# A change to a kernel

A Trainium2 kernel in Tile. Each change is traced through the code before it is run; then its result is given, and at the end why.

## The inputs

From the reference program:

~~~python
D_MODEL = 2048
BATCH = 1
SEQ = 256
DEPTH = 2
N_MIXERS = 2
N_MLSTM = (DEPTH + 1) // 2
N_GDN = DEPTH // 2
CHUNK = 64
EPS = 1e-6
ML_H = 4
ML_DV = D_MODEL // ML_H
ML_DQK = ML_DV // 2
GATE_SOFTCAP = 15.0
GK_H = 16
GV_H = 32
GD_K = 128
GD_V = 128
CONV_K = 4
MEM_LEN = 256
XA_H = 4
XA_DH = 128
D_FF = 4 * D_MODEL
ML_SPLITS = np.cumsum([ML_H * ML_DQK, ML_H * ML_DQK, ML_H * ML_DV, ML_H * ML_DV, ML_H]).tolist()
ML_IN = 2 * ML_H * ML_DQK + 2 * ML_H * ML_DV + 2 * ML_H
GDN_QKV = 2 * GK_H * GD_K + GV_H * GD_V
GDN_SPLITS = np.cumsum([GDN_QKV, GV_H * GD_V, GV_H]).tolist()
GDN_IN = GDN_QKV + GV_H * GD_V + 2 * GV_H
kernel_name = "hybrid_mlstm_gdn_memxattn_sandwich"
_drawn_inputs = setup_inputs
def setup_inputs(seed: int = 0) -> dict:
    key = jax.random.key(seed)
    ks = jax.random.split(key, 24)
    f32 = jnp.float32
    def nrm(k, shape, fan_in):
        return jax.random.normal(k, shape, f32) * (fan_in ** -0.5)
    def gain(k, shape):
        return 1.0 + 0.02 * jax.random.normal(k, shape, f32)
    dt = jnp.exp(jax.random.uniform(ks[20], (N_GDN, GV_H), f32) * (math.log(0.1) - math.log(0.001)) + math.log(0.001))
    return {
        "x": jax.random.normal(ks[0], (BATCH, SEQ, D_MODEL), f32),
        "mem": jax.random.normal(ks[1], (BATCH, MEM_LEN, D_MODEL), f32),
        "norm_g": gain(ks[2], (DEPTH, 6, D_MODEL)),
        "mem_norm_g": gain(ks[3], (D_MODEL,)),
        "w_mem_kv": nrm(ks[4], (D_MODEL, 2 * XA_H * XA_DH), D_MODEL),
        "w_xq": nrm(ks[5], (DEPTH, D_MODEL, XA_H * XA_DH), D_MODEL),
        "w_xo": nrm(ks[6], (DEPTH, XA_H * XA_DH, D_MODEL), XA_H * XA_DH),
        "w_up": nrm(ks[7], (DEPTH, D_MODEL, D_FF), D_MODEL),
        "w_down": nrm(ks[8], (DEPTH, D_FF, D_MODEL), D_FF),
        "mlstm_w_in": nrm(ks[9], (N_MLSTM, D_MODEL, ML_IN), D_MODEL),
        "mlstm_b_gates": jnp.concatenate([0.1 * jax.random.normal(ks[10], (N_MLSTM, ML_H), f32),
                                          3.0 + 3.0 * jax.random.uniform(ks[11], (N_MLSTM, ML_H), f32)], axis=-1),
        "mlstm_head_g": gain(ks[12], (N_MLSTM, ML_H * ML_DV)),
        "mlstm_w_out": nrm(ks[13], (N_MLSTM, ML_H * ML_DV, D_MODEL), ML_H * ML_DV),
        "gdn_w_in": nrm(ks[14], (N_GDN, D_MODEL, GDN_IN), D_MODEL),
        "gdn_conv_w": nrm(ks[15], (N_GDN, CONV_K, GDN_QKV), CONV_K),
        "gdn_a_log": jnp.log(jax.random.uniform(ks[16], (N_GDN, GV_H), f32, 1.0, 16.0)),
        "gdn_dt_bias": dt + jnp.log(-jnp.expm1(-dt)),
        "gdn_norm_g": gain(ks[17], (N_GDN, GD_V)),
        "gdn_w_out": nrm(ks[18], (N_GDN, GV_H * GD_V, D_MODEL), GV_H * GD_V),
    }
def setup_inputs(seed=0):
    import zlib
    import numpy as np
    out = dict(_drawn_inputs(seed))
    spreads = {}
    factors = {}
    for name, (base, spread) in spreads.items():
        noise = np.random.default_rng([zlib.crc32(name.encode()), seed]).standard_normal(out[name].shape)
        drawn = base * np.exp(spread * noise) if base else spread * noise
        out[name] = __import__('jax').numpy.asarray(drawn.astype(out[name].dtype))
    for name, factor in factors.items():
        out[name] = (out[name] * factor).astype(out[name].dtype)
    return out
~~~

## The kernel

This version passes the check below. Parts that the changes do not touch are left out, as marked.

~~~python
from contextlib import ExitStack
import concourse.bass as bass
from concourse import mybir
from concourse.masks import make_identity
from concourse._compat import with_exitstack
F32 = mybir.dt.float32
F32R = mybir.dt.float32r
AF = mybir.ActivationFunctionType
ALU = mybir.AluOpType
AX = mybir.AxisListType
PSUM = bass.MemoryType.PSUM
P = 128
T = 256
D = 2048
KB = D // P
UK = 4
UN = 512
EPS = 1e-6
ML_H, ML_DQK, ML_DV = 4, 256, 512
CAP = 15.0
GV_H, GK_H = 32, 16
GDN_QKV, GDN_Z = 8192, 4096
XA_H, XA_DH = 4, 128
D_FF = 8192
NQ = 8
FQ = D_FF // NQ
FK = FQ // P
FULL = (1, 2, 3, 4, 5)
URGENT = 200
COL_MEM, COL_HEAD, COL_GDN, COL_CONV = 192, 208, 224, 256
SOLVE_FROM = 6
class Weights:
    def __init__(self, tc, ctx, ahead, bufs):
        self.nc, self.tc = tc.nc, tc
        self.raw = ctx.enter_context(tc.tile_pool(name="wraw", bufs=bufs[0]))
        self.hi = ctx.enter_context(tc.tile_pool(name="whi", bufs=bufs[1]))
        self.lo = ctx.enter_context(tc.tile_pool(name="wlo", bufs=bufs[2]))
        self.plan, self.ready, self.ahead, self.done, self.taken = [], [], ahead, 0, 0
        self.first, self.splits, self.n_pair = 0, None, 0
    def add(self, key, w, k0, kn, n0, nn, tall=False):
        kk, un = (kn, P) if tall else (UK * P, UN)
        for n in range(n0, n0 + nn, un):
            w_n = min(un, n0 + nn - n)
            for k in range(k0, k0 + kn, kk):
                self.plan.append((key, w[k : min(k + kk, k0 + kn), n : n + w_n], None))
    def add_pair(self, key, w, k0, n0, parts, whole):
        src = w[k0 : k0 + 2 * P, n0 : n0 + 2 * UN]
        self.plan += [(key, src, (part, whole)) for part in parts]
    def begin_pair(self, key, src, part, whole):
        nc, i = self.nc, self.done
        nf = 4 if part else 3
        if part == 0:
            self.n_pair += 1
            if whole:
                raw = self.rawp.tile([P, UK, UN], F32, tag=f"xs{self.n_pair % 2}", name=f"rawp{i}")
                rows_ = [raw[:, 0:2, :], raw[:, 2:4, :]]
            else:
                rows_ = [self.raw.tile([P, 2, UN], F32, tag="raw", name=f"raw{i}_{r}") for r in range(2)]
# ... lines 59 to 61 left out
        (rows_, raw), sums = self.rows, self.sums
        hi, lo = [], []
        def split():
            ht = self.hi.tile([P, UK, UN], F32R, tag="hi", name=f"hi{i}")
            lt = self.lo.tile([P, UK, UN], F32R, tag="lo", name=f"lo{i}")
# ... lines 67 to 76 left out
            t = self.tsum.tile([P, UK, UN], F32, tag="tsum", name=f"tsum{i}")
# ... lines 78 to 93 left out
    def begin(self, place=None):
# ... lines 95 to 103 left out
        hi, lo, tiles, halves = [], [], [], []
        def take_tiles():
            if place:
                for j in range(kb):
                    for to, t in zip((hi, lo), place(j)):
                        to.append(t)
                return
            tiles.append(self.hi.tile([P, kb, un], F32R, tag="hi", name=f"hi{i}"))
            tiles.append(self.lo.tile([P, kb, un], F32R, tag="lo", name=f"lo{i}"))
            for to, t in zip((hi, lo), tiles):
                to += [t[:, j, :] for j in range(kb)]
        hb = kb // 2
        for k0 in range(0, kb, hb):
            raw = self.raw.tile([P, hb, un], F32, tag="raw", name=f"raw{i}_{k0}")
# ... lines 118 to 142 left out
    def prefetch(self, n):
        while self.done < min(len(self.plan), self.taken + n):
            for half in self.begin():
                with self.tc.high_priority(offset=self.first):
                    ins = half()
                if self.splits is not None and ins:
                    self.splits.append(ins[1])
    def take(self, key, ahead=None):
        self.prefetch(ahead or self.ahead)
        k, hi, lo, kb, n = self.ready[self.taken]
        assert k == key, (k, key)
        self.ready[self.taken] = None
        self.taken += 1
        return hi, lo, kb, n
@with_exitstack
def trunk(ctx: ExitStack, tc, x, mem, norm_g, mem_norm_g, w_mem_kv, w_xq, w_xo, w_up, w_down,
# ... lines 159 to 161 left out
    V, S, G, PE = nc.vector, nc.scalar, nc.gpsimd, nc.tensor
    const = ctx.enter_context(tc.tile_pool(name="const", bufs=1))
    ws = Weights(tc, ctx, ahead=3, bufs=(4, 3, 3))
    ws.rawp = const
    acts = ctx.enter_context(tc.tile_pool(name="acts", bufs=1))
    tmp = ctx.enter_context(tc.tile_pool(name="tmp", bufs=2))
    small = ctx.enter_context(tc.tile_pool(name="small", bufs=2))
    ps = ctx.enter_context(tc.tile_pool(name="ps", bufs=1, space=PSUM))
# ... lines 170 to 205 left out
    ident = const.tile([P, P], F32, name="ident")
    make_identity(nc, ident)
    ones = const.tile([P, P], F32, name="ones")
    G.memset(ones, 1.0)
    warm = const.tile([P, 1], F32, name="warm")
    eps_t = const.tile([P, 1], F32, name="eps_t")
    G.memset(eps_t, EPS)
    def mask(m, op, mult):
        G.memset(m, 1.0)
        G.affine_select(out=m, in_=m, compare_op=op, fill=0.0, base=0, pattern=[[mult, P]], channel_multiplier=-mult)
        return m
    masks, tri_gt = const.tile([P, 2, P], F32, name="masks"), const.tile([P, P], F32, name="tri_gt")
    tri_lt, tri_le = mask(masks[:, 0, :], ALU.is_gt, 1), mask(masks[:, 1, :], ALU.is_ge, 1)
    mask(tri_gt, ALU.is_gt, -1)
    def behind(ins, *others):
        for o in others:
            tc.add_manual_dep(ins.ins, o.ins.name, mybir.DependencyInfo(
                mybir.DependencyClass.NoSync, mybir.DependencyReason.DATA), reason="issue order")
    cols = const.tile([P, 512], F32, name="cols")
    rows = acts.tile([P, 4, P], F32, tag="h15", name="rows")
    mrows = small.tile([KB, P], F32, tag="mrows", bufs=1, name="mrows")
# ... lines 227 to 229 left out
    bg = const.tile([P, 8], F32, name="bg")
    d_ = nc.scalar.dma_start(mrows, mem_norm_g.rearrange("(k p) -> k p", p=P))
    warmed = S.sqrt(warm, ones[:, 0:1])
    behind(warmed, d_)
    def gain(l, s, kb):
        c = (l * 6 + s) * 16 + kb
        return cols[:, c : c + 1]
    def psum(name):
        return ps.tile([P, 512], F32, tag="ps", bufs=3, name=name)
    def acc(name):
        return ps.tile([P, 512], F32, tag="acc", bufs=5, name=name)
    def t256(name, bufs=4):
        return tmp.tile([P, T], F32, tag="t256", bufs=bufs, name=name)
    def feed(tok, c, h, gains, then=None, every=False):
        banks = [psum(f"ltp{kb}") for kb in range(c * 4, c * 4 + 4, 2)]
        for t in range(2):
# ... lines 246 to 249 left out
        for kb, p_ in zip(range(c * 4, c * 4 + 4, 2), banks):
            if then:
                then.pop(0)(v)
            for j in range(2):
                a, v = split_into(h[kb + j], p_[:, j * T : (j + 1) * T], gains(kb + j))
                avs.append((a, v))
        return avs if every else (a, v)
    class Rms:
        def __init__(self, name, n=4):
            self.ss, self.name, self.n = small.tile([P, 2, n], F32, tag=f"ss{n}{name}", name="ss" + name), name, n
        def add(self, src, t, c):
            if self.n == 4:
                junk = tmp.tile([P, 512], F32, tag="pair", bufs=3, name="junk")
            else:
                junk = acts.tile([P, 1024], F32, tag="y0", name="junk")
            return S.activation(junk, src, AF.Square, accum_out=self.ss[:, t, c : c + 1])
        def sums(self):
            r = small.tile([P, 2], F32, tag="s" + self.name, name="s" + self.name)
            V.tensor_reduce(r, self.ss, AX.X, ALU.add)
            return r
        def rstd(self):
            r = self.sums()
            rsqrt(r, r, 1.0 / D, eps_t)
            return r
    def split_into(dst, src, scale=None):
        if scale is None:
            a = S.copy(dst[:, 0:T], src)
            return a, V.tensor_tensor(dst[:, T:], src, dst[:, 0:T], ALU.subtract)
        a = S.activation(dst[:, 0:T], src, AF.Copy, scale=scale)
        return a, V.scalar_tensor_tensor(dst[:, T:], src, scale, dst[:, 0:T], ALU.mult, ALU.subtract)
    def add_square(sums, src, first, eng):
        if first:
            S.activation(sums, src, AF.Square)
        else:
            sq = t256("sq")
            S.activation(sq, src, AF.Square)
            eng.tensor_tensor(sums, sums, sq, ALU.add)
    def token_sums(parts, name):
        p_ = psum(name)
        for i, s_ in enumerate(parts):
            for t in range(2):
                PE.matmul(p_[:, 2 * t : 2 * t + 2], s_[:, t * P : (t + 1) * P], ones[:, 0:2], start=(i == 0 and t == 0),
                          stop=(i == len(parts) - 1), skip_group_check=True)
        return p_[:, 0:4:2]
    def rsqrt(dst, src, scale, bias):
        S.activation(dst, src, AF.Sqrt, bias=bias, scale=scale)
        V.reciprocal(dst, dst)
    def spread(dst, col0, col1):
        for t, c in enumerate((col0, col1)):
            PE.matmul(dst[:, t * P : (t + 1) * P], c.to_broadcast([P, P]), ident, start=True, stop=True)
    class Bank:
        def __init__(self, t, wide):
            self.t, self.wide = t, wide
    def extra_unit(tag, t0):
        def place(j):
            if not isinstance(tag, str):
                return [tag.tile([P, 384], F32R, name=f"xw{i}{j}") for i in range(2)]
            return [acts.tile([P, UN], F32R, tag=f"{tag}{t0 + 4 * i + j}", name=f"xw{tag}{i}{j}") for i in range(2)]
        return ws.begin(place)
# ... lines 309 to 389 left out
    def prod_few(key, srcs):
        hi, _, nk, n = ws.take(key)
        a = acc(key)
        for k in range(nk):
            PE.matmul(a[: 2 * n], hi[k][:, : 2 * n], srcs[k][:, :], start=(k == 0), stop=(k == nk - 1))
        d = join(Bank(a, True), key, 2 * n)
        two = small.tile([2 * n, n], F32, tag="two" + key, bufs=1, name="two" + key)
        V.tensor_tensor(two, ident[: 2 * n, 0:n], ident[: 2 * n, n : 2 * n], ALU.add)
        p_ = psum(key + "p")
        for t in range(2):
            PE.matmul(p_[:, t * n : (t + 1) * n], d[: 2 * n, t * P : (t + 1) * P], two, start=True, stop=True)
        return p_[:, 0 : 2 * n].rearrange("p (t n) -> p t n", t=2)
    def prod_tok(key, srcs, n_ch, evac, after=None, post=None, start=None, free=None, split=False):
        nk = len(srcs)
        steps = [(c, k) for c in range(n_ch) for k in range(0, nk, UK)]
        accs, units, end = {}, {}, [None]
        def fetch(i):
            c, k = steps[i]
            if k == 0:
                if start:
                    start(c)
                for t in range(2):
                    accs[c, t] = acc(f"{key}{c}_{t}")
            units[i] = ws.take(key, 2 if i == 0 and nk == UK else None)
        def run(i, t, j0=0, j1=UK):
            c, k = steps[i]
            hi, lo, kb, n = units[i]
            a = accs[c, t]
            for j in range(j0, j1):
                kk = k + j
                sh, sl = srcs[kk][:, t * P : (t + 1) * P], srcs[kk][:, T + t * P : T + (t + 1) * P]
                PE.matmul(a, sh, hi[j], start=(kk == 0), stop=False)
                PE.matmul(a, sh, lo[j], start=False, stop=False)
                end[0] = PE.matmul(a, sl, hi[j], start=False, stop=(kk == nk - 1))
        def done(i, t):
            c, k = steps[i]
            if k + UK == nk:
                evac(c, t, accs[c, t])
        pairs, i = [], 0
        while i < len(steps):
            two = i == len(steps) - 2 and (post or split)
            pairs.append((i, i + 1) if two else (i,))
            i += len(pairs[-1])
        for p_ in pairs:
            last = p_[-1] == len(steps) - 1
            for i in p_:
                fetch(i)
                if post and post.more and i == len(steps) - 4:
                    held = ws.begin()
# ... lines 439 to 462 left out
            if after:
                for i in p_:
                    after(steps[i][1] // UK)
        return end[0]
    def join(b, name, n=P, dst=None):
        a = b.t
# ... lines 469 to 479 left out
    def new_x():
        return [const.tile([P, D], F32, tag=f"xs{t}", name=f"xs{t}") for t in range(2)]
    xt, x_d = new_x(), tc.dram_tile([2, P, D], F32, name="x_d")
    class Chunk:
        def __init__(self, c):
            self.c = c
        def __getitem__(self, at):
            p, t, s_ = at
            lo = s_.start or 0
            hi = UN if s_.stop is None else s_.stop
            return xt[t][p, self.c * UN + lo : self.c * UN + hi]
    xk = [Chunk(c) for c in range(4)]
    def park(i):
        t, c = divmod(i, 2)
        x_ = xt[t][:, c * 1024 : (c + 1) * 1024]
        S.copy(x_[:1, 0:1], x_[:1, 0:1])
        nc.gpsimd.dma_start(x_d[t, :, c * 1024 : (c + 1) * 1024], x_)
    def unpark():
        xt[:] = new_x()
        for t in range(2):
            nc.gpsimd.dma_start(xt[t], x_d[t])
    def new_h(n=KB):
        return [acts.tile([P, 2 * T], F32R, tag=f"h{k}", name=f"h{k}") for k in range(n)]
    def new_u(n=KB):
        return [acts.tile([P, 2 * T], F32R, tag=f"u{k}", name=f"u{k}") for k in range(n)]
    def spread_sb(r, name):
        p_ = psum(name)
        spread(p_, r[:, 0:1], r[:, 1:2])
        b = acts.tile([P, T], F32, tag="rb", bufs=2, name="rb")
        S.copy(b, p_[:, 0:T])
        return b
    class Scales:
        def __init__(self, rstd, name):
            self.rstd, self.name, self.made = rstd, name, None
        def _make(self):
            if self.made is None:
                r = self.rstd()
                self.made = (r, spread_sb(r, self.name + "_rb"))
            return self.made
        tok = property(lambda self: self._make()[0])
        row = property(lambda self: self._make()[1])
    class Post:
        def __init__(self, l, s, nxt, bias=None, warm=False, early=False):
            self.l, self.s, self.nxt, self.bias, self.g, self.r = l, s, nxt, bias, {}, {}
            self.warm, self.added, self.last_a, self.last_v, self.first = warm, None, None, None, None
            self.y = [acts.tile([P, 2, 512], F32, tag=f"y{c}", name=f"y{c}") for c in range(4)]
            self.rms, self.pre, self.h = Rms("post"), {}, [None] * KB
            self.early, self.more, self.y3 = early, None, {}
            for ch in range(4 if early else 2):
                self.load_gain(ch)
        def load_gain(self, ch):
            if self.early:
                self.g[ch] = acts.tile([P, 512], F32, tag=f"u{12 + ch}", name=f"g{ch}")
            else:
                self.g[ch] = tmp.tile([P, 512], F32, tag="gain", name=f"g{ch}")
            src = norm_g[self.l : self.l + 1, self.s, ch * 512 : (ch + 1) * 512]
            (nc.gpsimd if self.early else nc.sync).dma_start(self.g[ch], src.to_broadcast([P, 512]))
        def add(self, ch, t, a, first):
            d = self.y[ch][:, t, :]
            return S.copy(d, a) if first else V.tensor_tensor(d, a, d, ALU.add)
        def take(self, ch, t, a, plus=False):
            d = self.y[ch][:, t, :]
            if plus:
                self.added = self.add(ch, t, a, False)
                a = d
            self.rms.add(a, t, ch)
            if ch == 0 and t == 0 and not self.warm:
                S.sqrt(warm, self.rms.ss[:, 0, 0:1])
            if ch == 2:
                p_ = self.pre[t] = small.tile([P, 1], F32, tag=f"pre{t}", name="pre")
                self.later(V.tensor_reduce(p_, self.rms.ss[:, t, 0:3], AX.X, ALU.add))
                V.scalar_tensor_tensor(p_, p_, 1.0 / D, self.bias[:, t : t + 1] if self.bias is not None else eps_t,
                                       ALU.mult, ALU.add)
            if ch == 3:
                r = self.r[t] = small.tile([P, 1], F32, tag=f"rpost{t}", name="rpost")
                S.activation(r, self.rms.ss[:, t, 3:4], AF.Sqrt, bias=self.pre[t], scale=1.0 / D)
                self.invert = lambda: V.reciprocal(r, r)
                if self.nxt and t == 0:
                    self.invert()
                if not self.nxt:
                    self.y3[t] = tmp.tile([P, 512], F32, tag="pair", bufs=3, name="y3")
                    V.tensor_tensor(self.y3[t], a, self.g[ch], ALU.mult)
                    self.invert()
                    return
                self.late = lambda: V.tensor_tensor(d, a, self.g[ch], ALU.mult)
                if self.nxt and t == 0:
                    self.residual(0, 0)
                    self.first = self.residual(1, 0)
                    self.late()
                return
            self.later(V.tensor_tensor(d, a, self.g[ch], ALU.mult))
            if t == 1 and ch < 2 and not self.early:
                self.load_gain(ch + 2)
        def later(self, ins):
            if self.first:
                behind(ins, self.first)
        def residual(self, ch, t):
            x_, y_ = xk[ch][:, t, :], self.y3[t] if ch == 3 and self.y3 else self.y[ch][:, t, :]
            return V.scalar_tensor_tensor(x_, y_, self.r[t], x_, ALU.mult, ALU.add)
        def act(self, ins):
            if self.last_a and ins is not self.last_a:
                behind(ins, self.last_a)
            self.last_a = ins
        def vec(self, ins):
            if self.last_v and ins is not self.last_v:
                behind(ins, self.last_v)
            self.last_v = ins
        def half(self, ch, t):
            banks = [psum(f"lth{ch}") for _ in range(2)]
            for i in (0, 2, 1, 3):
                PE.transpose(banks[i // 2][:, i % 2 * P : (i % 2 + 1) * P], xk[ch][:, t, i * P : (i + 1) * P], ident)
            for i in (0, 2, 1, 3):
                kb = ch * 4 + i
                if t == 0:
                    self.h[kb] = acts.tile([P, 2 * T], F32R, tag=f"h{kb}", name=f"h{kb}")
                g_, d, s_ = gain(*self.nxt, kb), self.h[kb], banks[i // 2][:, i % 2 * P : (i % 2 + 1) * P]
                self.act(S.activation(d[:, t * P : (t + 1) * P], s_, AF.Copy, scale=g_))
                self.vec(V.scalar_tensor_tensor(d[:, T + t * P : T + (t + 1) * P], s_, g_, d[:, t * P : (t + 1) * P],
                                                ALU.mult, ALU.subtract))
        def both(self, ch):
            self.h[ch * 4 : ch * 4 + 4] = [acts.tile([P, 2 * T], F32R, tag=f"h{kb}", name=f"h{kb}")
                                           for kb in range(ch * 4, ch * 4 + 4)]
            for a, v in feed(xk[ch], ch, self.h, lambda k: gain(*self.nxt, k), every=True):
                self.act(a)
                self.vec(v)
        def square(self, half, t):
            self.act(self.x_rms.add(xt[t][:, half * 1024 : (half + 1) * 1024], t, half))
        def split(self, half):
            self.order(*half(self.order))
        def order(self, a, v):
            self.act(a)
            self.vec(v)
        def ahead(self):
            self.half(0, 0)
        def advance(self):
            if self.added:
                self.vec(self.added)
            self.half(1, 0)
            self.x_rms = Rms("x", 2)
            return self
        def between(self, i):
# ... lines 621 to 639 left out
            else:
                if self.early:
                    self.split(self.units[0][1])
                self.both(3)
                if self.more:
                    self.square(1, 1)
                for half in self.units[0][2 if self.early else 1 :] + self.units[1][: 1 if self.more else 2]:
                    self.split(half)
                if not self.more:
# ... lines 649 to 653 left out
    kv = kv_stack.enter_context(tc.tile_pool(name="kv", bufs=1))
    kmT = kv.tile([P, XA_H, T], F32, name="kmT")
    vm = kv.tile([P, 2, 512], F32, name="vm")
    mtok = [acts.tile([P, 2, 512], F32, tag=f"y{c}", name=f"mtok{c}") for c in range(4)]
    mrms, xrms = Rms("mem"), Rms("x")
    def load(dst, src, c):
        return nc.sync.dma_start(dst[c], src[0, :, c * 512 : (c + 1) * 512].rearrange("(t p) d -> p t d", p=P))
    def squares(rms, tok, c, after):
        for t in range(2):
            behind(rms.add(tok[c][:, t, :], t, c), after)
# ... lines 664 to 675 left out
    def warm_up(n, other=None):
        for _ in range(n):
            m = PE.matmul(idle[:, 0:P], ident, ones, start=True, stop=True)
            if other:
                behind(m, other)
        return m
# ... lines 682 to 686 left out
    def columns(i0, i1):
        cps = psum("cps")
        for i in range(i0, i1):
            PE.transpose(cps[:, i * P : (i + 1) * P], rows[:, i, :], ident)
        V.tensor_copy(cols[:, i0 * P : i1 * P], cps[:, i0 * P : i1 * P])
    mh, h0 = new_u(), new_h(15)
    last = []
    def chain(a, v):
        if last:
            behind(a, last[0])
            behind(v, last[1])
        last[:] = a, v
    def load_x(c):
        behind(V.memset(xk[c][:1, 0, 0:1], 0.0), splits[2 * c + 5])
        for t in range(2):
            nc.sync.dma_start(xk[c][:, t, :], x[0, t * P : (t + 1) * P, c * 512 : (c + 1) * 512])
# ... lines 703 to 717 left out
    def next_chunk(u, other):
        if u == 3:
            return None
        if u:
            squares(mrms, mtok, u - 1, last[0])
        if u < 2:
            first.extend(ws.begin())
        return mem_chunk(u + 1, other)
# ... lines 726 to 733 left out
    h0 += [acts.tile([P, 2 * T], F32R, tag="h15", name="h15")]
    def x_chunk(c):
        a = feed(xk[c], c, h0, lambda k: gain(0, 0, k))[0]
        if c < 2:
            load_x(c + 2)
            squares(mrms, mtok, c + 2, a)
        else:
            squares(xrms, xk, c - 2, a)
    rm = []
    def ev_vm(c, t, a):
        if t == 0:
            rm.append(mrms.rstd())
        S.activation(vm[:, t, :], a, AF.Copy, scale=rm[0][:, t : t + 1])
# ... lines 747 to 754 left out
    def x_rest(c):
        if todo:
            k, t = todo.pop(0)
            xrms.add(xk[k][:, t, :], t, k)
    def mlstm(sc, h, rms, before):
        rs = Scales(rms.rstd, "ml")
        qk = [acts.tile([P, 2, T], F32, tag=f"u{f}", name=f"qk{f}") for f in range(8)]
        def ev_q(f, a):
            d = join(a, "q")
            V.scalar_tensor_tensor(qk[f][:, 0, :], d, ML_DQK ** -0.5, rs.row, ALU.mult, ALU.mult)
        def ev_k(f, a):
            d = join(a, "k")
            V.tensor_tensor(qk[f][:, 1, :], d, rs.row, ALU.mult)
        prod_feat("q", h, 8, ev_q, before=before)
        prod_feat("k", h, 8, ev_k)
        gz = small.tile([P, 2, 8], F32, tag="gz", name="gz")
# ... lines 771 to 773 left out
        th = small.tile([P, 2, 8], F32, tag="gz2", name="th")
        S.activation(th, gz, AF.Tanh, scale=1.0 / CAP)
        ig, e, u, um, lf = (small.tile([P, 2, 4], F32, tag=f"mg{i}", name=f"mg{i}") for i in range(5))
# ... lines 777 to 785 left out
        for hd in range(ML_H):
            l0 = sc.tile([P, T], F32, tag="l0", name="l0")
            l1 = sc.tile([P, P], F32, tag="l1", name="l1")
# ... lines 789 to 796 left out
            dm = sc.tile([P, 3, P], F32, tag="dm", name="dm")
            for blk, st in ((0, 0), (1, 1), (2, 0)):
                S.activation(dm[:, blk, :], ep[:, blk * P : (blk + 1) * P], AF.Exp, bias=ig[:, st, hd : hd + 1])
            for blk in range(2):
                V.tensor_tensor(dm[:, blk, :], dm[:, blk, :], tri_le, ALU.mult)
# ... lines 802 to 807 left out
            pm_ = sc.tile([P, 3, P], F32, tag="pm", bufs=4, name="pm")
# ... lines 809 to 816 left out
        rd = sc.tile([P, 8], F32, tag="rd", bufs=1, name="rd")
        nd = sc.tile([P, 8], F32, tag="nd", bufs=1, name="nd")
# ... lines 819 to 823 left out
        num = [acts.tile([P, 4, T], F32, tag=f"y{k}", name=f"num{k}") for k in range(4)]
        def head_out(hd):
            hs = sc.tile([P, T], F32, tag="hs", name="hs")
# ... lines 827 to 836 left out
            cb = sc.tile([P, 2], F32, tag="cb", name="cb")
# ... lines 838 to 848 left out
        def ev_v(c, t, a):
            if t == 0:
                vs[c] = sc.tile([P, 2, 512], F32, tag="v", name="v")
            S.activation(vs[c][:, t, :], a, AF.Copy, scale=rs.tok[:, t : t + 1])
            if t == 1:
                head_out(c)
        prod_tok("v", h, 4, ev_v)
        y = new_u()
        def ev_o(f, a):
            d = join(a, "o")
            V.tensor_tensor(d, d, rs.row, ALU.mult)
            S.activation(d, d, AF.Sigmoid)
            V.tensor_tensor(d, d, num[f // 4][:, f % 4, :], ALU.mult)
            split_into(y[f], d)
        prod_feat("o", h, KB, ev_o)
        return y, Post(0, 1, (0, 2))
    def out_proj(key, y, post, free, plus=False, more=None):
        post.more = more
        prod_tok(key, y, 4, lambda ch, t, a: post.take(ch, t, a, plus), post=post, free=free)
        return post.advance()
    def cross(sc, l, lead):
        h, rms = lead.h, lead.x_rms
        rs = small.tile([P, 2], F32, tag="rs", name="rs")
        kmT = sc.tile([P, XA_H, T], F32, bufs=1, name="kmT")
        nc.gpsimd.dma_start(kmT.rearrange("p h m -> p (h m)"), km_d)
        vm = sc.tile([P, 2, 512], F32, bufs=1, name="vm")
        nc.gpsimd.dma_start(vm.rearrange("p m d -> p (m d)"), vm_d)
        prs, sums, soft, then = [], [], [], {}
        def scales(c):
            if c == 3:
                rt = rms.rstd()
                V.tensor_scalar(rs, rt, XA_DH ** -0.5, None, ALU.mult)
                S.activation(warm, rt[:, 0:1], AF.Exp)
        def ev_q(f, b):
            qT = sc.tile([P, T], F32, tag="xq", name="xq")
# ... lines 884 to 888 left out
            mx = small.tile([P, 2], F32, tag="mx", name="mx")
            V.tensor_reduce(mx, sp.rearrange("p (t m) -> p t m", t=2), AX.X, ALU.max)
            V.scalar_tensor_tensor(mx, mx, -1.0, rs, ALU.mult, ALU.mult)
            pr = sc.tile([P, 2, T], F32, tag="pr", bufs=4, name="pr")
            sm = small.tile([P, 2], F32, tag="sm", name="sm")
            for t in range(2):
                a = S.activation(pr[:, t, :], sp[:, t * T : (t + 1) * T], AF.Exp, bias=mx[:, t : t + 1],
                                 scale=rs[:, t : t + 1], accum_out=sm[:, t : t + 1])
            sums.append(sm)
# ... lines 898 to 904 left out
        def attend(f):
            tp = psum("xt")
            for m in range(2):
                for t in range(2):
                    PE.transpose(tp[:, m * T + t * P : m * T + (t + 1) * P], prs[f][:, t, m * P : (m + 1) * P], ident)
            prT = sc.tile([P, 2, T], F32, tag="prT", name="prT")
            S.copy(prT, tp.rearrange("p (m t) -> p m t", m=2))
            op = psum("xop")
            for m in range(2):
                PE.matmul(op[:, 0:T], vm[:, m, f * P : (f + 1) * P], prT[:, m, :], start=(m == 0), stop=(m == 1))
            return split_into(o[f], op[:, 0:T])
# ... lines 916 to 921 left out
        attend(XA_H - 1)
        S.sqrt(warm, sums[-1][:, 0:1])
        return out_proj("xo", o, Post(l, 3, (l, 4), warm=True, early=True), (("h", 8), ("u", 4)))
    def mlp_bias(rms):
        s2 = small.tile([P, 2], F32, tag="s2", name="s2")
        V.tensor_scalar(s2, rms.sums(), 1.0 / D, EPS, ALU.mult, ALU.add)
        V.scalar_tensor_tensor(s2, s2, EPS, s2, ALU.mult, ALU.mult)
        return s2
    class Half:
        made, late = 0, []
        def __init__(self, mp, par, combine, by_dma=True):
            self.mp, self.combine, self.by_dma, self.forms = mp, combine, by_dma, []
            self.u = [acts.tile([P, 2 * T], F32R, tag=f"u{par * FK + k}", name=f"u{par * FK + k}") for k in range(FK)]
        def evac(self, f, b):
            if f % 4 == 0:
                self.full = self.mp.tile([P, 4, T], F32, tag="u32", bufs=2, name="u32")
            full, h_ = self.full[:, f % 4, :], t256("h_up")
            with tc.high_priority(offset=URGENT):
                S.copy(full, b.t[:, 0:T])
                a = S.copy(h_, b.t[:, T:])
            if self.by_dma:
                nc.gpsimd.dma_start(full, h_, accum_op=ALU.add)
                Half.flush(a)
            else:
                V.tensor_tensor(full, full, h_, ALU.add)
            Half.late.append((self, f, self.full))
            if not self.by_dma:
                Half.flush()
        @classmethod
        def flush(cls, other=None):
            for half, f, all_ in cls.late:
                full = all_[:, f % 4, :]
                a = S.activation(full, full, AF.Relu)
                if other:
                    behind(a, other)
                S.activation(full, full, AF.Square)
                split_into(half.u[f], full)
                if half.combine and f % 4 == 3:
                    half.combos(f // 4, all_)
            cls.late = []
        def combos(self, half, all_):
            a = all_.rearrange("p (j i) (t x) -> p j i t x", j=2, t=2)
            (a11, a21), (a12, a22) = ([a[:, :, i, t, :] for t in range(2)] for i in range(2))
            s_ = self.mp.tile([P, 4, 2, P], F32, tag="ssum", name="ssum")
            i = self.made % 3
            h_, l_ = (acts.tile([P, 4, 2, P], F32R, tag=f"y{2 + n}", name=f"s{n}") if i == 2 else
                      self.mp.tile([P, 4, 2, P], F32R, tag=f"s{n}{i}", name=f"s{n}") for n in range(2))
# ... lines 969 to 976 left out
        def form(self, i, j):
            h_, l_ = self.forms[j // 2]
            return h_[:, i, j % 2, :], l_[:, i, j % 2, :]
        def block(self, k, t):
            u = self.u[k]
            return u[:, t * P : (t + 1) * P], u[:, T + t * P : T + (t + 1) * P]
    def mlp(l, lead):
        mp_stack = ExitStack()
        mp = ws.tsum = mp_stack.enter_context(tc.tile_pool(name="mp", bufs=1))
        h = lead.h
        Half.made = 0
        cur = Half(mp, 0, True, False)
        prod_feat("up", h, FK, cur.evac, lead=lead)
        sums_d = tc.dram_tile([15, P, 512], F32, name="sums_d")
        post, kept = None, None
        written = set()
        def store(i, n, st):
            known = [k in written for k in range(i, i + n)]
            written.update(range(i, i + n))
            for k, m in ((0, n),) if len(set(known)) == 1 else ((k, 1) for k in range(n)):
                nc.gpsimd.dma_start(sums_d[i + k : i + k + m].rearrange("a p n -> p a n"), st[:, k : k + m, :],
                                    **(dict(accum_op=ALU.add) if known[k] else {}))
        def keep(i, tiles, tag=None):
            n = len(tiles)
            if tag:
                st = acts.tile([P, 2, 512], F32, tag=tag, name="kept")
            else:
                st = tmp.tile([P, 1, 512], F32, tag="pair", bufs=3, name="kept")
            for q, b in enumerate(tiles):
                S.copy(st[:, q, :], b)
            store(i, n, st)
        def keep_group(g, banks, part):
            if kept:
                for i in ((0, 1, 2), (3, 4, 5, 6))[part]:
                    V.tensor_tensor(kept[i], banks[i], kept[i], ALU.add)
            elif part == 0:
                keep(7 * g, banks[:2], "y0")
                keep(7 * g + 2, banks[2:3])
            else:
                keep(7 * g + 3, banks[3:5], "y1")
                keep(7 * g + 5, banks[5:6])
                keep(7 * g + 6, banks[6:7])
        def fetch(g):
            c11, c21, c12, m5 = (post.y[2 * g + ch][:, t, :] for ch in range(2) for t in range(2))
            m1, m6, m7 = (tmp.tile([P, 512], F32, tag="pair", bufs=3, name=f"m{i}") for i in range(3))
            k_ = [m1, c11, c12, m5, m6, m7, c21]
            for i, d in enumerate(k_):
                nc.gpsimd.dma_start(d, sums_d[7 * g + i])
            return k_
        def combine(k_):
            m1, c11, c12, m5, m6, m7, c21 = k_
            for d, a, b, op in ((m6, m6, m1, ALU.add), (m7, m7, m6, ALU.add), (c11, c11, m1, ALU.add),
                                (c12, c12, m6, ALU.add), (c12, c12, m5, ALU.add), (m5, m5, m7, ALU.add),
                                (c21, m7, c21, ALU.subtract)):
                V.tensor_tensor(d, a, b, op)
        def keep_plain(ch, t, a):
            st = tmp.tile([P, 1, 512], F32, tag="pair", bufs=3, name="kept")
            if (ch, t) == (0, 1):
                S.activation(st[:, 0, :], a, AF.Copy, scale=-1.0)
            else:
                S.copy(st[:, 0, :], a)
            i = {(0, 0): 8, (1, 0): 9, (0, 1): 13, (1, 1): 14}[ch, t]
            store(i, 1, st)
        for c in range(NQ - 1):
            nxt = Half(mp, (c + 1) % 2, c < NQ - 2)
            full, end = c in FULL, c == NQ - 2
            if end:
                post = Post(l, 5, (1, 0) if l == 0 else None)
                plain = fetch(1)
            for f in range(FK):
                hi, lo, nk, _ = ws.take("up")
                a = psum("up")
                for k in range(nk):
                    PE.matmul(a, hi[k], h[k][:, :], start=(k == 0), stop=False, skip_group_check=True)
                for k in range(nk):
                    PE.matmul(a[:, T:], lo[k], h[k][:, 0:T], start=False, stop=(k == nk - 1), skip_group_check=True)
                nxt.evac(f, Bank(a, True))
                if c == 0 and f in (1, 3, 4, 5):
                    park((1, 3, 4, 5).index(f))
                if end and f == 3:
                    combine(plain)
                    d = post.y[3][:, 1, :]
                    m = tmp.tile([P, 512], F32, tag="pair", bufs=3, name="m")
                    nc.gpsimd.dma_start(m, sums_d[14])
                    V.tensor_tensor(d, d, m, ALU.add)
                    kept = fetch(0)
                g, j, parts = (f // 4, f % 4, (0, 1)) if full else (0, f // 2, (f % 2,))
                if j == 0 and parts[0] == 0:
                    banks = [acc(f"m{i}") for i in range(5)] + [psum(f"m{i}") for i in range(5, 7)]
                for part in parts:
                    hi, lo, nf, _ = ws.take("down2")
                    if part == 0:
                        lhs = [cur.block(2 * j, 0), cur.block(2 * j + 1, 0), cur.form(3, j)]
                        to = (0, 1, 2)
                    else:
                        lhs = [cur.form(0, j), cur.form(1, j), cur.form(2, j), cur.block(2 * j + 1, 1)]
                        to = (3, 4, 5, 6)
                    for i in range(nf):
                        (sh, sl), a = lhs[i], banks[to[i]]
                        PE.matmul(a, sh, hi[i], start=(j == 0), stop=False)
                        PE.matmul(a, sh, lo[i], start=False, stop=False)
                        PE.matmul(a, sl, hi[i], start=False, stop=(j == FK // 2 - 1))
                    if j == FK // 2 - 1:
                        keep_group(g, banks, part)
            if end:
                combine(kept)
            if end:
                unpark()
            if not full:
                Half.flush()
                prod_tok("down", cur.u, 2, lambda ch, t, a: post.add(ch + 2, t, a, False) if end else
                         keep_plain(ch, t, a))
            cur = nxt
        mp_stack.close()
        u = cur.u
        post.bias = mlp_bias(lead.x_rms)
        if l == 0:
            return out_proj("down", u, post, (("h", 8), ("u", 0)), True)
        def last(ch, t, a):
            post.take(ch, t, a, True)
            if ch == 3:
                for i in range(4):
                    post.residual(i, t)
                    (nc.sync if i % 2 else nc.scalar).dma_start(out[0, t * P : (t + 1) * P, i * 512 : (i + 1) * 512],
                                                                xk[i][:, t, :])
        prod_tok("down", u, 4, last, split=True)
    def softplus(z, n):
        a, e, u, m, r = (acts.tile([P, 2, n], F32, tag=f"u{8 + i}", name="sp_" + nm) for i, nm in enumerate("aeumr"))
# ... lines 1105 to 1117 left out
    def gdn(g0, lead):
# ... lines 1119 to 1128 left out
        nrk = g0.tile([P, 2, GK_H], F32, name="nrk")
        bq = g0.tile([P, 2, GK_H], F32, name="bq")
        def conv(ch, a, dst):
            pad = gp.tile([P, 3 + T], F32, tag="pad", bufs=4, name="pad")
            G.memset(pad[:, 0:3], 0.0)
            d = join(a, "cv")
            padded.append(V.tensor_tensor(pad[:, 3:], d, rs.row, ALU.mult))
            w = [cols[:, COL_CONV + j * 64 + ch : COL_CONV + j * 64 + ch + 1] for j in range(4)]
            c = t256("cv")
            S.activation(c, pad[:, 3:], AF.Copy, scale=w[3])
            for j in range(3):
                V.scalar_tensor_tensor(c, pad[:, j : j + T], w[j], c, ALU.mult, ALU.add)
            S.activation(dst, c, AF.Silu)
        vts, padded, steps = {}, [], {3: 12, 4: 8, 5: 6, 6: 6}
        def prod_v(c):
            vts[c] = [acts.tile([P, 2, T], F32, tag=f"u{c % 2 * 2 + i}", name=f"vT{c}_{i}") for i in range(2)]
            return prod_tall("gv", h, 4, lambda f, a: conv(32 + c * 4 + f, a, vts[c][f // 2][:, f % 2, :]),
                             wide=c not in steps)
        def store_v(c):
            for t in range(2):
                vp = psum("vp")
                for f in range(4):
                    PE.transpose(vp[:, f * P : (f + 1) * P], vts[c][f // 2][:, f % 2, t * P : (t + 1) * P], ident)
                o_ = acts.tile([P, 512], F32, tag=f"u{14 + t}", name=f"v4_{c}_{t}")
                S.copy(o_, vp)
                nc.gpsimd.dma_start(v_d[c, :, t, :], o_)
        gp_stack = ExitStack()
        gp = gp_stack.enter_context(tc.tile_pool(name="gp", bufs=1))
        with tc.tile_pool(name="gd1", bufs=1) as sc:
            dtb = sc.tile([P, 32], F32, name="dtb")
            nc.scalar.dma_start(dtb, gdn_dt_bias[0:1].to_broadcast([P, 32]))
            na = sc.tile([P, 32], F32, name="na")
            nc.scalar.dma_start(na, gdn_a_log[0:1].to_broadcast([P, 32]))
            z = sc.tile([P, 2, 64], F32, name="ab_z")
            def gates():
# ... lines 1164 to 1168 left out
                lnb = sc.tile([P, 2, 32], F32, name="lnb")
                V.tensor_scalar(lnb, z[:, :, 0:32], -1.0, None, ALU.mult)
                g = sc.tile([P, 2, 32], F32, name="g")
# ... lines 1172 to 1178 left out
                cumr = acts.tile([32, 2 * P], F32, tag="u13", name="cumr")
                V.tensor_copy(cumr, p_[0:32, P : 3 * P])
                nc.gpsimd.dma_start(g_d, cumr)
                sufb = sc.tile([P, 32], F32, name="sufb")
                V.tensor_tensor(sufb, p_[:, 0:32], lnb[:, 0, :], ALU.add)
                cum = sc.tile([P, 2, 32], F32, name="cum")
                V.tensor_copy(cum, p_[:, 32:96].rearrange("p (t h) -> p t h", t=2))
                cml = sc.tile([P, 2, 32], F32, name="cml")
# ... lines 1187 to 1189 left out
            def load_rows(grp):
                rows_of[grp] = []
                for tt in range(2):
                    r_ = acts.tile([P, 4, P], F32, tag=f"u{8 + grp % 2 * 2 + tt}", name="grow")
                    src = g_d[grp * 4 : grp * 4 + 4, tt * P : (tt + 1) * P]
                    nc.gpsimd.dma_start(r_, src.unsqueeze(0).to_broadcast([P, 4, P]))
                    rows_of[grp].append(r_)
            def decays(grp):
                dm = [acts.tile([P, 2, 3, P], F32, tag=f"y{grp % 2 * 2 + i}", name="gdm") for i in range(2)]
# ... lines 1199 to 1212 left out
            def prod_q(c):
                def ev(f, a):
                    if f == 0:
                        qks[c] = [acts.tile([P, 2, T], F32, tag=f"u{(c % 2) * 4 + i}", name=f"gqk{c * 4 + i}")
                                  for i in range(4)]
                    conv(c * 4 + f, a, qks[c][f][:, 1, :])
                if c:
                    prod_tall("gq", h, 4, ev, wide=True)
                else:
                    prod_feat("gq", h, 4, ev, lead=lead)
                    behind(S.activation(na, na, AF.Exp), lead.last_a)
            def prod_k(c):
                prod_tall("gk", h, 4, lambda f, a: conv(16 + c * 4 + f, a, qks[c][f][:, 0, :]), wide=True)
            def norms(c):
                sp = psum("l2")
                for i in range(4):
                    sq = acts.tile([P, 2, T], F32, tag=f"u{12 + i % 2}", name="l2sq")
# ... lines 1230 to 1235 left out
                rk = sc.tile([P, 2, 4], F32, tag="rk", bufs=2, name="rk")
# ... lines 1237 to 1240 left out
            def pairs(grp):
                dm = decays(grp)
                at = g0.tile([P, 6, 4, P], F32, tag="at", name="at")
                for kh in range(2):
                    i = grp % 2 * 2 + kh
                    t_, rk = qks[grp // 2][i], rks[grp // 2]
                    gm = sc.tile([P, 2, 3, P], F32, tag="gm", bufs=2, name="gm")
# ... lines 1248 to 1267 left out
            def early_z(c):
                def ev(ch, t, a):
                    o_ = acts.tile([P, 512], F32, tag=f"u{14 + t}", name="zst")
                    S.activation(o_, a, AF.Silu, scale=rs.tok[:, t : t + 1])
                    nc.gpsimd.dma_start(z_d[c, :, t, :], o_)
                prod_tok("gz", h, 1, ev)
# ... lines 1274 to 1289 left out
            rkt = sc.tile([32, P], F32, name="rkt")
# ... lines 1291 to 1293 left out
        with tc.tile_pool(name="gd2", bufs=1) as sc:
            def solve():
                rki = sc.tile([P, 2, 1, 32], F32, name="rki")
                nc.gpsimd.dma_start(rki, rk_d.rearrange("r v (c i) -> (r v c) i", c=2))
                tm = sc.tile([P, 2, 32, 32], F32, name="tm")
                tn = [acts.tile([P, 32, 32], F32, tag=f"y{2 + i}", name="tnt") for i in range(2)]
                clear = G.memset(tm, 0.0)
                G.memset(tm.rearrange("p s c i -> p s (c i)")[:, :, 0:1024:33], 1.0)
                work = g0.tile([P, 2560], F32, tag="at", name="solve_w")
# ... lines 1303 to 1332 left out
        with tc.tile_pool(name="gd3", bufs=1) as sc:
            tfs = [sc.tile([P, 2, 4, P], F32, name=f"tf{i}") for i in range(2)]
            tns = [sc.tile([P, 2, 4, 64], F32, name=f"tn{i}") for i in range(2)]
# ... lines 1336 to 1338 left out
            ab = g0.tile([P, 6, 4, P], F32, tag="at", name="ab")
            half = [slice(c2 * 64, c2 * 64 + 64) for c2 in range(2)]
            vs, zss = {}, {}
            def load(grp):
                vs[grp] = sc.tile([P, 2, 512], F32, tag="vt", bufs=2, name="vt")
# ... lines 1344 to 1354 left out
            def load_ab(grp, i):
                if grp < GV_H // 4:
                    nc.gpsimd.dma_start(ab[:, i * 3 : i * 3 + 3], at_d[grp][:, i * 3 : i * 3 + 3])
            def load_z(grp):
                if 4 <= grp < GV_H // 4:
                    zss[grp] = sc.tile([P, 2, 512], F32, tag="zs", name="zs")
                    nc.gpsimd.dma_start(zss[grp], z_d[grp - 4])
            def together(m, first):
                if first:
                    behind(m, first)
                return first or m
            def core(grp, zs, ys):
# ... lines 1367 to 1407 left out
                na_ = tmp.tile([P, 512], F32, tag="pair", bufs=3, name="na")
# ... lines 1409 to 1435 left out
                ss = sc.tile([P, 2, 4], F32, tag="ss", bufs=2, name="ss")
                for tt in range(2):
# ... lines 1438 to 1443 left out
                    sq = tmp.tile([P, 4, P], F32, tag="pair", bufs=3, name="osq")
# ... lines 1445 to 1467 left out
            def gate(g4):
                zs = acts.tile([P, 2, 512], F32, tag=f"y{g4 % 2}", name="zs")
                prod_tok("gz", h, 1, lambda ch, t, a: S.activation(zs[:, t, :], a, AF.Silu, scale=rs.tok[:, t : t + 1]))
                return zs
# ... lines 1472 to 1481 left out
            def later(ch):
                core(4 + ch, zss.pop(4 + ch), y2[ch * 4 : ch * 4 + 4])
            post = Post(1, 1, (1, 2))
            prod_tok("g_out", y, 4, lambda ch, t, a: post.add(ch, t, a, True), start=later)
            return y2, post
    for l in range(2):
        if l == 0:
            with tc.tile_pool(name="ml", bufs=2) as sc:
                y, post = mlstm(sc, h0, xrms, x_rest)
        else:
            ws.first = 400
            with tc.tile_pool(name="g0", bufs=1) as g0:
                y, post = gdn(g0, lead)
            ws.first = 0
        with tc.tile_pool(name="wx", bufs=1) as wx:
            key, free = (("g_out", (("u", 8), ("u", 0))), ("m_out", (("h", 8), ("u", 0))))[l == 0]
            lead = out_proj(key, y, post, free, l == 1, wx)
            with tc.tile_pool(name="xa", bufs=2) as sc:
                lead = cross(sc, l, lead)
        lead = mlp(l, lead)
_INS = ["x", "mem", "norm_g", "mem_norm_g", "w_mem_kv", "w_xq", "w_xo", "w_up", "w_down", "mlstm_w_in",
        "mlstm_b_gates", "mlstm_head_g", "mlstm_w_out", "gdn_w_in", "gdn_conv_w", "gdn_a_log", "gdn_dt_bias",
        "gdn_norm_g", "gdn_w_out"]
def kernel(**inputs):
# ... lines 1506 to 1511 left out
    for name in _INS:
        a = np.ascontiguousarray(inputs[name])
        arrays[f"in_{name}"] = a
        args.append(nc.dram_tensor(f"in_{name}", a.shape, mybir.dt.from_np(a.dtype), kind="ExternalInput").ap())
    args.append(nc.dram_tensor("out_x", inputs["x"].shape, F32, kind="ExternalOutput").ap())
# ... lines 1517 to 1521 left out
~~~

## The check

Each version is built for the chip and then run in the instruction-level simulator with its race detector on. The run must end, and the outputs must be finite and agree with the reference within bounds. A version can fail by a data race, a semaphore race, a deadlock, NaN or inf, wrong values, a read of memory that it has not written, or a refusal by the build. The simulator fills memory that was never written with NaN and refuses most reads of bytes that still belong to an earlier tile. Tile gives a tile its slot at its first write; tiles of one tag take their slots in the order in which the code first writes them, while other ready work may be reordered; a deadlock over slots is found when the kernel is built.

## Change 1, to the kernel above

~~~diff
--- before.py
+++ after.py
@@ -519,13 +519,13 @@
         tok = property(lambda self: self._make()[0])
         row = property(lambda self: self._make()[1])
     class Post:
-        def __init__(self, l, s, nxt, bias=None, warm=False, early=False):
+        def __init__(self, l, s, nxt, bias=None, warm=False, early=False, gains=True):
             self.l, self.s, self.nxt, self.bias, self.g, self.r = l, s, nxt, bias, {}, {}
             self.warm, self.added, self.last_a, self.last_v, self.first = warm, None, None, None, None
             self.y = [acts.tile([P, 2, 512], F32, tag=f"y{c}", name=f"y{c}") for c in range(4)]
             self.rms, self.pre, self.h = Rms("post"), {}, [None] * KB
             self.early, self.more, self.y3 = early, None, {}
-            for ch in range(4 if early else 2):
+            for ch in range(4 if early else 2 if gains else 0):
                 self.load_gain(ch)
         def load_gain(self, ch):
             if self.early:
@@ -1018,7 +1018,11 @@
                 keep(7 * g + 6, banks[6:7])
         def fetch(g):
             c11, c21, c12, m5 = (post.y[2 * g + ch][:, t, :] for ch in range(2) for t in range(2))
-            m1, m6, m7 = (tmp.tile([P, 512], F32, tag="pair", bufs=3, name=f"m{i}") for i in range(3))
+            if g:
+                m1, m6, m7 = (tmp.tile([P, 512], F32, tag="pair", bufs=3, name=f"m{i}") for i in range(3))
+            else:
+                two = mp.tile([P, 2, 512], F32, tag="ssum", name="m16")
+                m1, m6, m7 = two[:, 0, :], two[:, 1, :], tmp.tile([P, 512], F32, tag="gain", name="m7")
             k_ = [m1, c11, c12, m5, m6, m7, c21]
             for i, d in enumerate(k_):
                 nc.gpsimd.dma_start(d, sums_d[7 * g + i])
@@ -1041,8 +1045,8 @@
             nxt = Half(mp, (c + 1) % 2, c < NQ - 2)
             full, end = c in FULL, c == NQ - 2
             if end:
-                post = Post(l, 5, (1, 0) if l == 0 else None)
-                plain = fetch(1)
+                post = Post(l, 5, (1, 0) if l == 0 else None, gains=False)
+                plain, kept = fetch(1), fetch(0)
             for f in range(FK):
                 hi, lo, nk, _ = ws.take("up")
                 a = psum("up")
@@ -1053,13 +1057,12 @@
                 nxt.evac(f, Bank(a, True))
                 if c == 0 and f in (1, 3, 4, 5):
                     park((1, 3, 4, 5).index(f))
-                if end and f == 3:
+                if end and f == 5:
                     combine(plain)
                     d = post.y[3][:, 1, :]
                     m = tmp.tile([P, 512], F32, tag="pair", bufs=3, name="m")
                     nc.gpsimd.dma_start(m, sums_d[14])
                     V.tensor_tensor(d, d, m, ALU.add)
-                    kept = fetch(0)
                 g, j, parts = (f // 4, f % 4, (0, 1)) if full else (0, f // 2, (f % 2,))
                 if j == 0 and parts[0] == 0:
                     banks = [acc(f"m{i}") for i in range(5)] + [psum(f"m{i}") for i in range(5, 7)]
@@ -1080,6 +1083,8 @@
                         keep_group(g, banks, part)
             if end:
                 combine(kept)
+                for ch in range(2):
+                    post.load_gain(ch)
             if end:
                 unpark()
             if not full:
~~~

### Trace

1. The hunks in diff order.
   - `Post.__init__` gains `gains=True`; with `gains=False` and `early=False` no `load_gain` runs, so the tmp tag `gain` is untouched there.
   - `fetch(g)`: for g=1 m1, m6, m7 stay on tmp tag `pair` (3 slots). For g=0, m1 and m6 become halves of `two`, mp tag `ssum`, [P,2,512] F32, and m7 becomes a tmp tile on tag `gain`.
   - At c=6 (`end`), `Post` is made with `gains=False`, and `fetch(0)` runs right after `fetch(1)`, before the f loop.
   - `combine(plain)` and the sums_d[14] addition move from f=3 to f=5; the old `kept = fetch(0)` there goes.
   - After `combine(kept)`, `load_gain(0)` and `load_gain(1)` run.

2. Sizes. `two` is 2*512*4 = 4096 B per partition. The other `ssum` tile, `[P, 4, 2, P]` F32, is 4*2*128*4 = 4096 B. A `gain` tile is 2048 B in both uses. No tag grows, so space is unchanged. The new tiles are SBUF F32 destinations of a gpsimd DMA and operands of vector adds: PSUM plus SBUF in `keep_group`, SBUF plus SBUF in `combine`. Both are legal.

3. Tag `gain`, default 2 bufs in tmp. Are both slots free at c=6? The preceding `Post` in each layer is the cross one with `early=True`, whose gains sit on tags u12 to u15. The last `gain` users before the mlp belong to the mixer's out projection and are read before the mlp. At c=6, m7 takes one slot. `load_gain(0)` takes the other, and `load_gain(1)` waits for m7's last reader, `(c21, m7, c21, ALU.subtract)` in `combine(kept)`, which precedes it in code. The first read of `self.g[ch]` comes in `out_proj` or `last`, after the loop. In `take`, `load_gain(ch + 2)` still serves chunks 2 and 3. This closes.

4. Tag `pair`, 3 slots. `fetch(1)` takes all three. Does anything take a fourth before `combine(plain)`? Between f=0 and f=5 the printed calls include `ws.take`, `nxt.evac` (among others tags t256, u32), `psum` and `acc`, and none of them takes `pair`. `keep_group` fires only at j=3, which is f=6 and f=7. At f=5 `combine(plain)` comes first, then `m` takes a slot. This closes.

5. Values of `kept`. `keep_group` tests `if kept:`. With the early fetch it is true throughout c=6, but the calls are at f=6 (part 0) and f=7 (part 1). Formerly it was set at f=3, also before those. At c=5, the last full pass, `kept` is still None, so the sums go to sums_d. Rows 0 to 6 are last accumulated at c=5, g=0, f=3 (`full`, j = f%4 = 3); rows 7 to 13 at f=7. Tile orders `fetch` reads after those stores through sums_d. Same values as before.

6. Tags y0 and y1 under `fetch(0)`. The destinations are `post.y[0]` and `post.y[1]`, made after the c=5 `keep(..., "y0")` and `"y1"` staging tiles. Those are released once their stores have read them. Nothing printed at c=6 takes y0 or y1 again before the sums are finished. For y2 and y3, `combos` uses them when `made % 3 == 2`. Seven halves with combine (the first one and those of c=0 to 5) make 14 calls, numbered 0 to 13 if each call adds one (that increment is not printed). Number 13 gives 1, so the last call stays in mp. This closes on that assumption.

7. Tag `ssum`. mp is opened with `bufs=1` and neither tile names its own count, so there is one slot. Who else takes it, and when? `combos` does, from `Half.flush`. In `evac` with `by_dma` true the order is `Half.flush(a)` and then `Half.late.append((self, f, self.full))`, so each f is flushed by the next evac.
   - c=5: evac f=0 flushes f=7 of the c=4 half. Evac f=4 flushes f=3 of the c=5 half, so `combos(0)` takes `ssum`. Evac f=7 flushes f=6, then appends f=7.
   - End of c=5: `full` is true, so `if not full: Half.flush()` does not run. `cur = nxt`, and f=7 of that half is still in `late`.
   - c=6 top: `fetch(1)`, then `fetch(0)`, whose DMA of m1 is the first write of `two` and takes the slot after `combos(0)` of c=5.
   - c=6, f=0: `nxt.evac` calls `Half.flush(a)`. The pending entry has `half.combine` true (5 < 6) and 7 % 4 == 3, so `combos(1, all_)` runs with `s_ = self.mp.tile([P, 4, 2, P], F32, tag="ssum", ...)`.

   So an `ssum` tile is requested after `two` in code order, while `two` is live.

8. Can `two` be released before `combos(1)` needs the slot? The last accesses of its halves: m1 = kept[0] and m6 = kept[4] are updated by `V.tensor_tensor(kept[i], banks[i], kept[i], ALU.add)` and then read in `combine(kept)`. For kept[4] the bank is banks[4], fed in part 1 by `lhs[1] = cur.form(1, j)`. `form` reads `self.forms[j // 2]`. For j=2 (f=5) and j=3 (f=7) that is forms[1], the pair made by `combos(1)` of the same `cur`.

   Chain: `s_` of `combos(1)` waits for release of `two`. `two` waits for its add from banks[4]. banks[4] waits for the matmuls of j=2 and j=3. Those wait for forms[1], which waits for `combos(1)`. This is a cycle.

9. Does reordering help? Tiles of one tag are first written in code order, so `s_` cannot precede `two`. `two` cannot be released early either, since its accessors include `combine(kept)`. The body of `combos` after the allocations is left out (lines 969 to 976). `s_` is the only scratch it allocates for the block sums and it takes a slot only at its first write, so the cycle rests on those lines writing `s_`, which the tile's role implies. In the former code all `fetch(0)` scratch was on `pair`, and `ssum` had no holder outside `combos`, so this cycle did not exist.

10. The rest. `unpark` after the loads is unchanged. The f=5 move of the sums_d[14] addition still precedes `prod_tok("down", ...)`, whose evac adds into `post.y[2]` and `post.y[3]`. Nothing there fails.

11. Weighing. The single finding is the one-slot `ssum` tag: the early `fetch(0)` holds it across the pending `combos(1)` at c=6, f=0, and its release depends on that call's result. It does not depend on timing and arises already in layer 0. No data race or wrong value is met first, because the slot schedule cannot be completed. The forecast is a deadlock over slots, found when the kernel is built.

Verdict before the run: it deadlocks (chance of passing: 4 in 100).

### Result

The version deadlocked.

~~~text
DeadlockException: Deadlock detected!
Tile g1_10653 (needed by I-10654, InstDMACopy from kernel.py::536) is waiting for a slot of tag 'gain' of pool 'tmp' (bufs=2); all of that tag's slots are held by g0_10651, m7_10036.
Tile ssum_10096 (needed by I-10100, InstTensorTensor from kernel.py::971) is waiting for a slot of tag 'ssum' (without tag= or offset=, a tile's tag is its name) of pool 'mp' (bufs=1); all of that tag's slots are held by m16_10035.
Tile xs0_10655 (needed by I-10657, InstDMACopy from kernel.py::500) is waiting for a slot of tag 'xs0' (without tag= or offset=, a tile's tag is its name) of pool 'const' (bufs=1); all of that tag's slots are held by rawp243_10473.
Tile rawp425_21669 (needed by I-21670, InstDMACopy from kernel.py::60) is waiting for a slot of tag 'xs1' of pool 'const' (bufs=1); all of that tag's slots are held by xs1_10656.
Tile raw246_0_10567 (needed by I-10568, InstDMACopy from kernel.py::118) is waiting for a slot of tag 'raw' of pool 'wraw' (bufs=4); all of that tag's slots are held by raw242_0_10412, raw242_8_10414, raw244_0_10498, raw244_8_10500.
Tile hi242_10416 (needed by I-10418, InstTensorCopy from kernel.py::137) is waiting for a slot of tag 'hi' of pool 'whi' (bufs=3); all of that tag's slots are held by hi239_10323, hi240_10349, hi241_10397.
Tile u32_10388 (needed by I-10390, InstTensorCopy from kernel.py::940) is waiting for a slot of tag 'u32' (without tag= or offset=, a tile's tag is its name) of pool 'mp' (bufs=2); all of that tag's slots are held by u32_10087, u32_9653.
Tile up_10422 (needed by I-10423, InstMatmult from kernel.py::1054) is waiting for a slot of tag 'ps' of pool 'ps' (bufs=3); all of that tag's slots are held by m5_10110, m6_10111, up_10355.
If the tiles on a line above must be live at the same time, raise bufs= for their tag or give some of them another tag.
  line 1522, in kernel: with tile.TileContext(nc) as tc:
~~~

## Trying a fix

Steps 7 and 8 found it: m16_10035, the tile two, holds the single ssum slot that ssum_10096 of the pending combos(1) needs; g1_10653 waits behind m7_10036 as a consequence. The repair tried here writes two after the flush in the first evac of c=6.

~~~diff
--- before.py
+++ after.py
@@ -1047,5 +1047,5 @@
             if end:
                 post = Post(l, 5, (1, 0) if l == 0 else None, gains=False)
-                plain, kept = fetch(1), fetch(0)
+                plain = fetch(1)
             for f in range(FK):
                 hi, lo, nk, _ = ws.take("up")
@@ -1056,4 +1056,6 @@
                     PE.matmul(a[:, T:], lo[k], h[k][:, 0:T], start=False, stop=(k == nk - 1), skip_group_check=True)
                 nxt.evac(f, Bank(a, True))
+                if end and f == 0:
+                    kept = fetch(0)
                 if c == 0 and f in (1, 3, 4, 5):
                     park((1, 3, 4, 5).index(f))
~~~

The evac at f=0 flushes f=7 of the c=5 half, so combos(1) takes ssum first and frees it after its own sums. The c=6 half has combine false, so nothing asks for ssum after two. m7 leaves one gain slot for g0 and frees the other in combine(kept). No tile grows, and kept is set before keep_group at f=6. The remaining risk is a second slot fault, perhaps on pair, hidden by the first. Chance of passing: 88 in 100.

The patched version passed the check.

The run confirms that moving `fetch(0)` behind the first `nxt.evac` of c=6 lets the build complete and the check pass; nothing was run on a chip. The patch cures the fault for the check. It gives up issuing the g=0 loads before the f loop, and keeps them ahead of their old place at f=3. Calling `Half.flush()` before `fetch(0)` looks like another place to mend; no run tested it.

## Why change 1 failed

The stated check gives one half of the deciding rule: tiles of one tag are first written in the code's order. The other half is Tile's release of a tile, which waits for every access to it. Before the change, `fetch(0)` kept its scratch on `pair` and ran at f=3, after the evac at f=0 had flushed the pending entry, so both the tag and the place protected these lines.

On a chip. The build stops while the instructions are being ordered, so no program exists and nothing reaches a chip.

The trace in hindsight. The forecast of a deadlock was right, and steps 7 and 8 decided it. Step 9 rested on left-out lines of `combos`; the message supports it, since the waiting `ssum` tile is needed by an InstTensorTensor at a line in that range. Step 6 assumed the unprinted increment of `made`; its 14 calls and 13 % 3 = 1 recount correctly under that assumption, which neither the message nor the pass tests directly. Step 3's wait of `load_gain(1)` on m7 also appears in the message as a consequence, and the patched version keeps that order. The pass shows no second fault.

To carry over. When scratch is moved onto a tag that a deferred helper also takes, list the helper's calls still pending at the new first write. Check whether every slot of the tag can then be held by a tile whose last access depends on one of those calls; with one slot, the new tile alone is enough.
